# A change to a kernel

A Trainium2 kernel in Tile. Each change is traced through the code before it is run; then its result is given, and at the end why.

## The inputs

From the reference program:

~~~python
D_MODEL = 1024
BATCH = 1
SEQ = 256
DEPTH = 1
CONV_WIDTH = 512
CONV_KERNEL = 31
N_HEADS = 8
QK_NOPE_DIM = 64
QK_ROPE_DIM = 32
V_HEAD_DIM = 64
Q_LORA_RANK = 384
KV_LORA_RANK = 256
ROPE_THETA = 10000.0
Q_BLOCK = 128
QK_HEAD_DIM = QK_NOPE_DIM + QK_ROPE_DIM
MLA_WIDTH = N_HEADS * V_HEAD_DIM
D_FF = 2816
FFN_KERNEL = 3
N_BRANCHES = 2
NORM_EPS = 1e-6
IN_SPLITS = (2 * CONV_WIDTH, Q_LORA_RANK, KV_LORA_RANK, QK_ROPE_DIM, N_BRANCHES * D_MODEL)
D_IN = 2 * CONV_WIDTH + Q_LORA_RANK + KV_LORA_RANK + QK_ROPE_DIM + N_BRANCHES * D_MODEL
DEPTH_2 = 2
CHUNK = 64
RMS_EPS = 1e-6
POOL_WINDOWS = (2, 4, 8, 16)
N_POOL_GROUPS = len(POOL_WINDOWS)
POOL_WIDTH = D_MODEL // 2
POOL_GROUP = POOL_WIDTH // N_POOL_GROUPS
CONV_CH = D_MODEL // 2
CONV_K = 3
MIX_IN0 = POOL_WIDTH + 3 * CONV_CH
HEAD_DIM = 64
N_Q_HEADS = D_MODEL // HEAD_DIM
N_KV_HEADS = 2
Q_PER_KV = N_Q_HEADS // N_KV_HEADS
WINDOW = 128
WINDOW_CHUNKS = -(-WINDOW // CHUNK)
N_BUCKETS = 32
MAX_DISTANCE = 128
def setup_inputs(seed=0):
    out = dict(first_inputs(seed))
    for name, value in second_inputs(seed + 1).items():
        if name != "x":
            out[name + "_2"] = value
    return out
def setup_inputs(seed=0):
    import zlib
    import numpy as np
    out = dict(_drawn_inputs(seed))
    spreads = {}
    factors = {'conv_ln_b': 2.702,
     'q_norm_g': 8.0,
     'kv_norm_g': 3.246,
     'ev_norm_ffn_2': 3.09,
     'od_norm_mix_2': 3.952,
     'od_sinks_2': 64.0,
     'od_b_o_2': 10.242,
     'od_norm_ffn_2': 2.67,
     'final_norm_2': 23.222,
     'od_b_qkv_2': 3.76}
    for name, (base, spread) in spreads.items():
        noise = np.random.default_rng([zlib.crc32(name.encode()), seed]).standard_normal(out[name].shape)
        drawn = base * np.exp(spread * noise) if base else spread * noise
        out[name] = __import__('jax').numpy.asarray(drawn.astype(out[name].dtype))
    for name, factor in factors.items():
        out[name] = (out[name] * factor).astype(out[name].dtype)
    return out
~~~

## The kernel

This version passes the check below. Parts that the changes do not touch are left out, as marked.

~~~python
import math
from collections import deque
from contextlib import ExitStack
import numpy as np
import concourse.bass as bass
import concourse.bacc as bacc
import concourse.tile as tile
from concourse import mybir
from concourse.bass_utils import run_bass_kernel_spmd
F32 = mybir.dt.float32
F32R = mybir.dt.float32r
I32 = mybir.dt.int32
AF = mybir.ActivationFunctionType
ALU = mybir.AluOpType
AX = mybir.AxisListType
PSUM = bass.MemoryType.PSUM
T = 256
D = 1024
KD = 8
FF = 2816
KF = 22
FE = 3584
NE = 8
H1 = 8
EPS = 1e-6
BAND = 384
TWO_PI = 6.283185307179586
C1 = 6.28125
C2 = 0.0019350051879882812
C3 = TWO_PI - C1 - C2
NCAP = 128
EARLY = 0
MANUAL = False
N_MORE = 5
LEAD0 = 8
LEAD1 = 13
N_HALF = 5
AHEAD = 3
NBG = 5
PG = 8
HASTE = 300
CONV_FIRST = 15
BRIEF = {"late_xe", "late_h", "late_ht", "late_o", "hl", "bias", "xqh", "xql", "K", "Q", "gate", "V", "P", "cy", "csq"}
PLAIN = {("conv_in", 0), ("conv_in", 1)} | {("gates", i) for i in range(PG)}
N_MM = 5
N_RAW = 6
N_PAIR = 26
def _tiles(w, cols, k0=0, kn=None):
    kt = w.shape[0] // 128
    kn = kt if kn is None else kn
    v = w.reshape(kt, 128, w.shape[1])[k0:k0 + kn][:, :, cols]
    return np.ascontiguousarray(v.transpose(1, 0, 2)).reshape(128, -1)
def _span(a, n):
    return np.arange(a, a + n)
def _perm_heads():
    return np.concatenate([np.concatenate([_span(64 * i, 64), _span(64 * (8 + i), 64)]) for i in range(8)])
def _dense_chunks():
    out = []
    def full(name, tag, k, starts, n=256):
        for s in starts:
            out.append((name, tag, _span(s, n), 0, k))
    for a in (0, 512, 256, 768):
        full("w_in", "conv_in", 8, [a])
    kr = 1664
    swap = np.concatenate([_span(kr + 16, 16), _span(kr, 16)])
    rope = np.concatenate([_span(kr - 64, 64), _span(kr, 32), swap])
    qkv = np.concatenate([_span(1024, 640), rope])
    for i in range(3):
        out.append(("w_in", "lat", qkv[256 * i:256 * i + 256], 0, 8))
    full("w_in", "gates", 8, [1696 + 256 * i for i in range(EARLY)])
    for half in range(2):
        cols = []
        for h in range(4 * half, 4 * half + 4):
            b = 96 * h
            cols += [_span(b, 96), _span(b + 80, 16), _span(b + 64, 16)]
        out.append(("w_uq", "uq", np.concatenate(cols), 0, 3))
    kn = np.concatenate([_span(128 * h, 64) for h in range(8)])
    vn = kn + 64
    out.append(("w_ukv", "ukv", np.concatenate([kn, vn]), 0, 2))
    full("w_in", "gates", 8, [1696 + 256 * i for i in range(EARLY, 8)])
    full("w_conv_out", "conv_out", 4, [0, 512], 512)
    full("w_mla_out", "mla_out", 4, [0, 512], 512)
    full("w_out", "out1", 8, [0, 256, 512, 768])
    for i in range(11):
        full("w_ffn_up", "ffn1", 8, [256 * i, FF + 256 * i])
    def down(name, tag):
        for c in range(4):
            for k0, kn in ((0, 8), (8, 8), (16, 6)):
                out.append((name, tag, _span(256 * c, 256), k0, kn))
    down("w_ffn_down", "down1")
    full("ev_w_in_2", "ev_in", 8, [0, 256, 1024, 1536, 1280, 1792, 512, 768])
    full("ev_w_out_2", "ev_out", 8, [0, 256, 512, 768])
    for i in range(11):
        full("ev_ffn_gate_2", "ffn2", 8, [256 * i])
        full("ev_ffn_up_2", "ffn2", 8, [256 * i])
    down("ev_ffn_down_2", "down2")
    out.append(("od_w_qkv_2", "kv", _span(1024, 256), 0, 8))
    q = _perm_heads()
    for i in range(4):
        out.append(("od_w_qkv_2", "q", q[256 * i:256 * i + 256], 0, 8))
    full("od_w_o_2", "od_out", 8, [0, 256, 512, 768])
    return out
CHUNKS = _dense_chunks()
SIZES = [len(c[2]) * c[4] for c in CHUNKS]
STARTS = np.concatenate([[0], np.cumsum(SIZES)]).astype(np.int64) * 128
_VECS = [
    ("norm1_g", 8), ("conv_dw_w", 124), ("conv_dw_b", 4), ("conv_ln_g", 4), ("conv_ln_b", 4),
    ("b_conv_out", 8), ("q_norm_g", 3), ("kv_norm_g", 2), ("norm2_g", 8), ("ffn_dw_w", 132),
    ("ffn_dw_b", 44), ("norm_f_g", 8), ("ev_norm_mix_2", 8), ("ev_pool_scale_2", 4),
    ("ev_conv_w_2", 12), ("ev_norm_ffn_2", 8), ("od_norm_mix_2", 8), ("b_q", 8), ("b_kv", 2),
    ("od_b_o_2", 8), ("od_norm_ffn_2", 8), ("od_router_2", 64), ("trig", 3), ("count", 64),
]
POFF = {}
NP = 0
for _n, _c in _VECS:
    POFF[_n] = (NP, _c)
    NP += _c
def _vec(a):
    a = np.asarray(a)
    a = a.reshape(-1, a.shape[-1])
    r, c = a.shape
    return np.ascontiguousarray(a.reshape(r, c // 128, 128).transpose(2, 1, 0)).reshape(128, -1)
def _trig_columns():
    inv = (1.0 / (np.float32(10000.0) ** (np.arange(0, 32, 2, dtype=np.float32) / np.float32(32)))).astype(np.float32)
    p = np.arange(128)
    freq = inv[p % 16]
    turn = np.where(p < 96, 0.25, np.where(p < 112, 0.5, 0.0)).astype(np.float32)
    phase = (turn.astype(np.float64) * TWO_PI).astype(np.float32)
    return np.stack([freq, turn, phase], 1).astype(np.float32)
def _counts():
    t = np.arange(16, dtype=np.float32) + 1
    rows = [np.float32(1.0) / np.minimum(t, np.float32(w)) for w in (2, 4, 8, 16)]
    return np.broadcast_to(np.concatenate(rows).astype(np.float32), (128, 64))
def _buckets():
    nb, ex = 16, 8
    rel = np.arange(BAND) - 255
    n = np.abs(rel)
    nf = np.maximum(n, 1).astype(np.float32)
    large = ex + (np.log(nf / np.float32(ex)) / np.float32(math.log(128 / ex)) * np.float32(nb - ex)).astype(np.int32)
    large = np.minimum(large, nb - 1)
    b = np.where(rel > 0, nb, 0) + np.where(n < ex, n, large)
    return (np.arange(32)[:, None] == b[None, :]).astype(np.float32)
def _at(j, part):
    if part == 4:
        return 6 * j + 8 if j < 6 else 40
    return part + (6 * j - 2 if j else 0)
def _square_consts():
    i = np.eye(128, dtype=np.float32)
    u = np.triu(np.ones((128, 128), np.float32), 1)
    j = np.broadcast_to(np.arange(128, dtype=np.float32), (128, 128))
    return np.concatenate([i, u, j], 1)
def _layout(a):
    g = {n: np.asarray(v) for n, v in a.items()}
    for n, v in g.items():
        if n not in ("x", "positions", "rel_bias_2", "norm_f_g", "final_norm_2"):
            g[n] = v[0]
    wd = np.empty(int(STARTS[-1]), np.float32)
    for (name, _, cols, k0, kn), s, z in zip(CHUNKS, STARTS, SIZES):
        wd[s:s + 128 * z] = _tiles(g[name], cols, k0, kn).reshape(-1)
    o = np.ascontiguousarray(g["od_w_o_2"][_perm_heads()])
    for i, c in enumerate(CHUNKS):
        if c[1] == "od_out":
            wd[STARTS[i]:STARTS[i + 1]] = _tiles(o, c[2]).reshape(-1)
# ... lines 164 to 176 left out
    for n, (s, c) in POFF.items():
        pv[:, s:s + c] = g[n] if n in ("trig", "count") else _vec(g[n])
    return {
        "x_t": np.ascontiguousarray(g["x"][0].reshape(T, 8, 128).transpose(2, 1, 0)).reshape(128, 2048),
# ... lines 181 to 187 left out
class Stream:
    def __init__(self, k, srcs, plain):
        self.k, self.srcs, self.plain, self.wide, self.lead = k, srcs, plain, None, LEAD0
        self.loaded = self.split = self.used = 0
        self.halves = [(i, q) for i, (_, n) in enumerate(srcs) for q in range(1 if i in plain else -(-n // 1024))]
        self.raw, self.parts = {}, {}
    def load(self, upto):
        nc = self.k.nc
        while self.loaded < min(upto, len(self.srcs)):
            i = self.loaded
            ap, n = self.srcs[i]
            more = self.wide is not None and (i - self.wide) % (N_RAW + N_MORE) < N_MORE
            t = (self.k.more if more else self.k.raw).tile([128, 2048], F32, name="raw")
            nc.sync.dma_start(t[:, :n], ap)
            self.raw[i] = t
            self.loaded += 1
    def halve(self):
# ... lines 205 to 213 left out
        hi = self.k.whi.tile([128, 1024], F32R, name="whi")
        lo = self.k.wlo.tile([128, 1024], F32R, name="wlo")
# ... lines 216 to 218 left out
        self.parts.setdefault(i, []).append((hi, lo, n))
    def next(self, kn, held=0):
        i = self.used
        self.load(i + self.lead)
        while self.split < len(self.halves) and (self.halves[self.split][0] <= i or self.ahead(i) < min(AHEAD, N_HALF - 2 - held)):
            self.halve()
        self.used += 1
        cols = self.srcs[i][1] // kn
        out = []
        for hi, lo, n in self.parts.pop(i):
            out += [(hi[:, c:c + cols], lo if lo is None else lo[:, c:c + cols]) for c in range(0, n, cols)]
        return out
    def ahead(self, i):
        return sum(len(v) for j, v in self.parts.items() if j > i)
class Act:
    def __init__(self, tiles):
        self.p = tiles
    def __getitem__(self, i):
        return self.p[i // 2][:, i % 2]
class Body:
    def __init__(self, tc, ctx, aps, dbg=None, stop=None):
        self.tc, self.nc, self.ctx, self.a, self.dbg_aps, self.stop = tc, tc.nc, ctx, aps, dbg or {}, stop
        self.bg = deque()
    def dbg(self, name, act, n=128):
        if name in self.dbg_aps:
            for i, t in enumerate(act.p):
                t = t if t.dtype == F32 else t.bitcast(F32)
                self.nc.gpsimd.dma_start(self.dbg_aps[name][:n, 2 * i:2 * i + 2], t[:n])
    def par(self, name, i=0, n=1):
        s, _ = POFF[name]
        return self.vecs[:, s + i:s + i + n]
    def pair(self, name, dt=F32, shape=(128, 2, 256)):
        return (self.bp if name in BRIEF and self.bp else self.pp).tile(list(shape), dt, name=name, tag="pair")
    def act(self, name, n, dt=F32):
        return Act([self.pair(name, dt) for _ in range(n // 2)])
    def parts(self, name, n=8):
        return self.act(name + "h", n, F32R), self.act(name + "l", n, F32R)
    def row(self, name, shape=(128, 256), dt=F32):
        return self.rp.tile(list(shape), dt, name=name, tag="row")
    def small(self, name, n):
        return self.sm.tile([128, n], F32, name=name, tag=f"s{n}")
    def bank(self, shape=(128, 2, 256), name="mm", bufs=N_MM):
        return self.ps.tile(list(shape), F32, name=name, bufs=bufs)
    def aux(self, shape=(128, 2, 256)):
        return self.bank(shape, "aux", 8 - N_MM)
    def run_bg(self, n=1):
        for _ in range(n):
            while self.bg:
                g = self.bg[0]
                if next(g, "end") == "end":
                    self.bg.popleft()
                    continue
                self.bg.rotate(-1)
                break
    def drain_bg(self):
        while self.bg:
            self.run_bg()
    def mm(self, out, a, b, start, stop):
        self.nc.tensor.matmul(out, a, b, start=start, stop=stop, skip_group_check=True)
    def next(self, kn, held=0):
        self.w = self.st.next(kn, held)
    def mm3(self, ps, kn, nf, x, k0=0, first=True, last=True, c0=0):
        for k, (hi, lo) in enumerate(self.w):
            xh, xl = (None, None) if lo is None else (x[0][k0 + k], x[1][k0 + k])
            for f in range(nf):
                cs = slice(c0 + 128 * f, c0 + 128 * f + 128)
                if lo is None:
                    self.mm(ps[:, f], hi[:, cs], x[2][k0 + k], first and k == 0 and f == 0, last and k == kn - 1)
                    continue
                self.mm(ps[:, f], hi[:, cs], xh, first and k == 0 and f == 0, False)
                self.mm(ps[:, f], hi[:, cs], xl, False, False)
                self.mm(ps[:, f], lo[:, cs], xh, False, last and k == kn - 1)
    def dense(self, x, kn=8, c0=0, new=True, k0=0):
        if new:
            self.next(kn)
        ps = self.bank()
        self.mm3(ps, kn, 2, x, k0, c0=c0)
        return ps
    def halve(self, h, l, src, scale=None):
        nc = self.nc
        if scale is None:
            nc.scalar.activation(h, src, AF.Copy)
            nc.vector.tensor_sub(l, src, h.bitcast(F32))
        else:
            nc.scalar.activation(h, src, AF.Identity, scale=scale)
            nc.vector.scalar_tensor_tensor(l, src, scale, h.bitcast(F32), op0=ALU.mult, op1=ALU.subtract)
    def halve_scaled(self, dst, j, src, name):
        for f in range(2):
            self.halve(dst[0][2 * j + f], dst[1][2 * j + f], src[:, f], self.par(name, 2 * j + f))
    def stat(self):
        return {"acc": self.pair("acc"), "n": 0}
    def stat_add(self, s, v):
        nc = self.nc
        if s["n"] == 0:
            nc.scalar.activation(s["acc"], v, AF.Square)
        else:
            sq = self.pair("sq")
            nc.scalar.activation(sq, v, AF.Square)
            nc.vector.tensor_add(s["acc"], s["acc"], sq)
        s["n"] += 1
    def total(self, tiles):
        ps = self.aux()
        for i, t in enumerate(tiles):
            self.mm(ps[:, 0], self.ones, t, i == 0, i == len(tiles) - 1)
        return ps[:, 0]
    def inv_rms(self, name, ps, n):
        r = self.row(name)
        self.nc.scalar.activation(r, ps, AF.Sqrt, scale=1.0 / n, bias=self.eps)
        self.nc.vector.reciprocal(r, r)
        return r
    def stat_rms(self, name, s, n=D):
        return self.inv_rms(name, self.total([s["acc"][:, 0], s["acc"][:, 1]]), n)
    def both(self, t):
        return t[:, None, :].to_broadcast([128, 2, 256])
    def body(self):
        tc, nc, ctx, a = self.tc, self.nc, self.ctx, self.a
        self.n_raw = N_RAW
        pool = lambda n, b, **kw: ctx.enter_context(tc.tile_pool(name=n, bufs=b, **kw))
        self.cp = pool("cp", 1)
        self.raw, self.whi, self.wlo = pool("rawp", self.n_raw), pool("whip", N_HALF), pool("wlop", N_HALF)
        self.sm, self.rp, self.pp = pool("sm", 8), pool("rp", 8), pool("pp", N_PAIR)
        self.brief = ExitStack()
        self.bp = self.brief.enter_context(tc.tile_pool(name="bp", bufs=4 * N_MORE))
        self.ps = pool("psp", 1, space=PSUM)
        self.dram = pool("dramp", 1, space=bass.MemoryType.DRAM)
        if MANUAL:
            ctx.enter_context(tc.manual_schedule())
        else:
            ctx.enter_context(tc.manual_schedule(engines={mybir.EngineType.SP}))
        wd, we = a["w_dense"], a["w_exp"]
# ... lines 349 to 354 left out
        self.vecs = self.cp.tile([128, NP], F32, name="vecs")
# ... lines 356 to 358 left out
        self.sq = self.cp.tile([128, 384], F32, name="squares")
        nc.gpsimd.dma_start(self.sq, a["squares"])
        self.ident, self.upper, self.iota = (self.sq[:, 128 * i:128 * i + 128] for i in range(3))
        self.ones = self.cp.tile([128, 128], F32, name="ones")
        nc.vector.memset(self.ones, 1.0)
        self.eps = self.cp.tile([128, 1], F32, name="eps")
        nc.vector.memset(self.eps, EPS)
        self.st.load(3)
        self.identr = self.cp.tile([128, 128], F32R, name="identr")
# ... lines 368 to 389 left out
    def trig(self):
        nc = self.nc
        pi = self.row("posi", dt=I32)
        nc.gpsimd.dma_start(pi, self.a["pos"].partition_broadcast(128).rearrange("p a t -> p (a t)"))
        self.tg = self.row("trig")
        ang, n = self.tg, self.row("turns")
        nc.vector.tensor_copy(n, pi)
        nc.vector.tensor_scalar(ang, n, self.par("trig", 0), None, op0=ALU.mult)
# ... lines 398 to 405 left out
    def block1(self):
        nc = self.nc
        u = self.cp.tile([128, 4, 286], F32, name="wide")
# ... lines 409 to 411 left out
        for i in range(2):
            x = self.xn if i else self.xg
            val, gate, z = self.dense(x), self.dense(x), self.pair("z")
            y = u[:, 2 * i:2 * i + 2, 15:271]
            if i == 0:
                nc.vector.tensor_mul(y, val, self.both(self.rstd))
                nc.vector.tensor_mul(z, gate, self.both(self.rstd))
                val, gate = y, z
            nc.scalar.activation(z, gate, AF.Sigmoid)
            nc.vector.tensor_mul(y, val, z)
        lat = self.act("lat", 6)
        kr, t = self.pair("kr"), self.pair("krt")
        for i in range(3):
            p = self.dense(self.xn)
            if i < 2:
                nc.scalar.activation(lat.p[i], p, AF.Copy)
            else:
                nc.scalar.activation(lat[4], p[:, 0], AF.Copy)
                nc.vector.tensor_mul(t[64:96, 0], p[64:96, 1], self.tg[64:96])
                nc.vector.tensor_mul(t[64:96, 1], p[96:, 1], self.tg[96:])
            self.run_bg(2)
        self.K, self.Q = self.act("K", 8), self.act("Q", 8)
# ... lines 434 to 437 left out
        for name, a, b, n in (("q", 0, 3, 384), ("kv", 3, 5, 256)):
# ... lines 439 to 442 left out
            for k in range(a, b):
                nc.vector.scalar_tensor_tensor(lat[k], lat[k], self.par(name + "_norm_g", k - a), r,
                                               op0=ALU.mult, op1=ALU.mult)
                self.halve(lp[0][k], lp[1][k], lat[k])
        gates = self.act("gate", 16)
        self.gate_i = 0
        def gate():
            p = self.dense(self.xn)
            nc.scalar.activation(gates.p[self.gate_i], p, AF.Copy)
            self.gate_i += 1
            self.run_bg(NBG)
        for _ in range(EARLY):
            gate()
        cb = self.both(self.tg)
        for half in range(2):
# ... lines 458 to 472 left out
        V = []
        for b in range(2):
            p = self.bank((128, 512))
            ts = slice(128 * b, 128 * b + 128)
            for k in range(2):
# ... lines 478 to 481 left out
                self.mm(p, kh, lo, False, k == 1)
            V.append(self.pair("V", shape=(128, 512)))
            nc.scalar.activation(V[b], p, AF.Copy)
        self.dbg("Q", self.Q, 96)
# ... lines 486 to 488 left out
        for _ in range(CONV_FIRST):
            next(conv)
        self.bg.append(conv)
        self.bg.append(self.mla(V, o))
        for _ in range(EARLY, 8):
            gate()
        self.drain_bg()
        self.dbg("ch", self.conv[0])
# ... lines 497 to 514 left out
        self.dbg("x1", self.x)
    def project(self, y, gname, bias=None):
        s, xn = self.stat(), self.parts("xn")
        for j in range(4):
            self.residual(j, self.dense(y), s, xn, gname, bias)
        self.rstd, self.xn = self.stat_rms("rstd", s), xn
    def residual(self, j, ps, s, xn, gname, bias=None):
        nc = self.nc
        x = self.x.p[j]
        if bias is None:
            nc.vector.tensor_add(x, ps, x)
        else:
            for f in range(2):
                nc.vector.scalar_tensor_tensor(x[:, f], ps[:, f], self.par(bias, 2 * j + f), x[:, f],
                                               op0=ALU.add, op1=ALU.add)
        self.stat_add(s, x)
        if xn is not None:
            self.halve_scaled(xn, j, x, gname)
    def conv31(self, u):
        nc = self.nc
        y = self.act("cy", 4)
        n = 0
        for c in range(4):
            w = lambda j: self.par("conv_dw_w", 31 * c + j)
            nc.vector.tensor_scalar(y[c], u[:, c, 0:256], w(0), self.par("conv_dw_b", c), op0=ALU.mult, op1=ALU.add)
            for j in range(1, 31):
                nc.vector.scalar_tensor_tensor(y[c], u[:, c, j:j + 256], w(j), y[c], op0=ALU.mult, op1=ALU.add)
                n += 1
                if n % 4 == 0:
                    yield
        mu = self.row("mu")
        nc.scalar.activation(mu, self.total([y[c] for c in range(4)]), AF.Copy, scale=1.0 / 512)
        yield
        for p in y.p:
            nc.vector.tensor_sub(p, p, self.both(mu))
        sq = self.act("csq", 4)
        for p, q in zip(y.p, sq.p):
            nc.scalar.activation(q, p, AF.Square)
# ... lines 553 to 558 left out
        for c in range(4):
            nc.scalar.activation(y[c], y[c], AF.Silu, scale=self.par("conv_ln_g", c), bias=self.par("conv_ln_b", c))
        yield
        for i in range(2):
            self.halve(self.conv[0].p[i], self.conv[1].p[i], y.p[i])
    def mla(self, V, o):
        nc = self.nc
        scale = 96.0 ** -0.5
        P, PT = {}, {}
        po = None
        def scores(h):
# ... lines 570 to 576 left out
            for q in range(2):
                self.last_exp = nc.scalar.activation(p[:, q], ps[:, q], AF.Exp, bias=mx[:, q:q + 1], scale=scale,
                                                     accum_out=mx[:, 2 + q:3 + q])
            nc.vector.reciprocal(mx[:, 2:], mx[:, 2:])
# ... lines 581 to 583 left out
        def turn(h):
            ps = self.aux()
            for k in range(2):
                for q in range(2):
                    nc.tensor.transpose(ps[:, k, 128 * q:128 * q + 128], P[h][:, q, 128 * k:128 * k + 128], self.ident)
            t = self.pair("PT")
            nc.scalar.activation(t, ps, AF.Copy)
            PT[h] = t
# ... lines 592 to 608 left out
    def ffn_mul(self, g, u):
        h, l = self.pair("hh", F32R), self.pair("hl", F32R)
        self.nc.vector.tensor_mul(g, g, u)
        self.halve(h, l, g)
        self.hid[0].p.append(h)
        self.hid[1].p.append(l)
    def down(self, done):
        for j in range(4):
            ps = self.bank()
            for k0, kn in ((0, 8), (8, 8), (16, 6)):
                self.next(kn)
                self.mm3(ps, kn, 2, self.hid, k0, k0 == 0, k0 == 16)
            done(j, ps)
    def ffn1(self):
# ... lines 623 to 625 left out
        for i in range(11):
            ys = []
            for part in range(2):
# ... lines 629 to 631 left out
                for f in range(2):
                    t = 22 * part + 2 * i + f
                    w = lambda j: self.par("ffn_dw_w", 3 * t + j)
                    nc.scalar.activation(y[:, f], z[:, f], AF.Identity, scale=w(1), bias=self.par("ffn_dw_b", t))
                    nc.vector.scalar_tensor_tensor(y[:, f, 1:], z[:, f, :255], w(0), y[:, f, 1:],
                                                   op0=ALU.mult, op1=ALU.add)
# ... lines 638 to 645 left out
        def done(j, ps):
            self.residual(j, ps, s, None, None)
            for f in (2 * j, 2 * j + 1):
                nc.scalar.activation(x2[f], self.x[f], AF.Identity, scale=self.par("norm_f_g", f))
            self.halve_scaled(xn, j, x2.p[j], "ev_norm_mix_2")
            self.stat_add(s2, x2.p[j])
        self.down(done)
        r1 = self.stat_rms("rf", s)
        t = self.row("ms")
        nc.vector.tensor_mul(t, self.total([s2["acc"][:, 0], s2["acc"][:, 1]]), r1)
        nc.vector.tensor_mul(t, t, r1)
# ... lines 657 to 662 left out
    def even(self):
        nc = self.nc
        rb = self.both(self.rstd)
        pw = self.pair("poolw", shape=(128, 4, 128))
        nc.gpsimd.dma_start(pw, self.a["pool_w"].rearrange("p (g c) -> p g c", g=4))
        u = self.wide
        nc.gpsimd.memset(u[:, :, :16], 0.0)
        ping = [self.cp.tile([128, 272], F32, name=f"ping{i}") for i in range(2)]
# ... lines 671 to 676 left out
        def pool():
            for g in range(4):
                ug = u[:, g, :272]
                for n in range(g + 1):
                    src, d = (ping[(n + 1) % 2] if n else ug), ping[n % 2]
                    nc.vector.tensor_add(d[:, 16:], src[:, 16:], src[:, 16 - (1 << n):272 - (1 << n)])
                yield
                t = self.row("pl")
                nc.vector.scalar_tensor_tensor(t, d[:, 16:], 0.5 ** (g + 1), ug[:, 16:],
                                               op0=ALU.mult, op1=ALU.subtract)
# ... lines 687 to 734 left out
    def bias_table(self):
        nc = self.nc
        oh, rb = self.pair("buckets", shape=(32, BAND)), self.row("relb", (32, 16))
        nc.gpsimd.dma_start(oh, self.a["buckets"])
        nc.gpsimd.dma_start(rb, self.a["rel_bias"])
        ps = self.aux((128, BAND))
        self.mm(ps[:16], rb, oh, True, True)
        t = self.pair("band", shape=(16, BAND))
        nc.scalar.activation(t, ps[:16], AF.Copy)
        self.skew = self.dram.tile([16, 128 * BAND], F32, name="skew")
        nc.gpsimd.dma_start(self.skew.rearrange("h (q r) -> h q r", q=128),
                            t[:, None, :].to_broadcast([16, 128, BAND]))
    def bias_load(self):
        nc = self.nc
        self.bias = Act([self.pair("bias") for _ in range(8)])
        for i, t in enumerate(self.bias.p):
            src = bass.AP(tensor=self.skew.tensor, offset=self.skew.offset + 2 * i * 128 * BAND + 127,
                          ap=[[BAND - 1, 128], [128 * BAND, 2], [1, 256]])
            nc.gpsimd.dma_start(t, src)
            nc.gpsimd.memset(t[:64, :, 192:], -1e30)
            nc.gpsimd.memset(t[64:, :, :64], -1e30)
    def odd(self):
# ... lines 757 to 759 left out
        nc.gpsimd.dma_start(self.sinks, self.a["sinks"].partition_broadcast(128).rearrange("p a t -> p (a t)"))
        gw = self.pair("gw", shape=(128, 8, 8))
        nc.vector.tensor_mul(gw, self.par("od_router_2", 0, 64).rearrange("p (k e) -> p k e", e=NE),
                             self.par("od_norm_ffn_2", 0, 8)[:, :, None].to_broadcast([128, 8, 8]))
        kv, z = self.pair("kv"), self.pair("z")
        nc.vector.tensor_mul(z, self.dense(self.xn), rb)
        for f in range(2):
            nc.scalar.activation(kv[:, f], z[:, f], AF.Identity, bias=self.par("b_kv", f))
        ps = self.aux((128, 2, 128))
        for b in range(2):
            nc.tensor.transpose(ps[:, b], kv[:, 1, 128 * b:128 * b + 128], self.ident)
        V = self.row("V2", (128, 2, 128))
# ... lines 772 to 774 left out
        self.Q = Act([])
        live = []
        def step():
            for g in live[::-1]:
                if next(g, "end") == "end":
                    live.remove(g)
        for j in range(4):
            p, z, q = self.dense(self.xn), self.pair("z"), self.pair("q")
            nc.vector.tensor_mul(z, p, rb)
            for f in range(2):
                nc.scalar.activation(q[:, f], z[:, f], AF.Identity, bias=self.par("b_q", 2 * j + f))
            self.Q.p.append(q)
            for i in (2 * j, 2 * j + 1):
# ... lines 788 to 794 left out
        self.more = self.brief.enter_context(self.tc.tile_pool(name="more", bufs=N_MORE, reuse_waits="tile"))
        self.st.wide, self.st.lead = self.st.loaded, LEAD1
        s = self.stat()
        self.x0 = [[self.pair("x0", shape=(128, 512)) for _ in range(2)] for _ in range(2)]
        self.xt = [[self.pair("xt", shape=(128, 512)) for _ in range(2)] for _ in range(2)]
        self.low = self.small("low", 8)
        nc.vector.tensor_scalar(self.low, self.iota[:, :NE], -8.0, None, op0=ALU.add)
        lg = self.aux((128, 2, 8))
        self.ex = {}
        for j in range(4):
            ps = self.dense(o)
            with self.tc.high_priority(offset=HASTE):
# ... lines 807 to 822 left out
                if j == 3:
                    place()
                    S = self.slots(0)
# ... lines 826 to 831 left out
    def attend(self, i, kv, V, o):
        nc = self.nc
        s1, s0 = self.pair("s1"), self.row("s0", (128, 2, 128))
        for g in range(2):
            h, r = 8 * g + i, slice(64 * g, 64 * g + 64)
            ps = self.aux((128, BAND))
            self.mm(ps[:, :256], self.Q[i][r, 128:], kv[r, 0], True, True)
            self.mm(ps[:, 256:], self.Q[i][r, :128], kv[r, 0, :128], True, True)
            nc.vector.scalar_tensor_tensor(s1[:, g], ps[:, :256], 0.125, self.bias[h], op0=ALU.mult, op1=ALU.add)
            nc.vector.scalar_tensor_tensor(s0[:, g], ps[:, 256:], 0.125, self.bias[h][:, 128:], op0=ALU.mult, op1=ALU.add)
        m = self.small("m", 16)
        mx, nm, sm, se = (m[:, 4 * n:4 * n + 4].rearrange("p (b g) -> p b g", b=2) for n in range(4))
# ... lines 844 to 849 left out
        for b, s in ((0, s0), (1, s1)):
            for g in range(2):
                nc.scalar.activation(s[:, g], s[:, g], AF.Exp, bias=nm[:, b, g:g + 1], accum_out=sm[:, b, g:g + 1])
        nc.scalar.activation(se, se, AF.Exp)
        nc.vector.tensor_add(sm, sm, se)
# ... lines 855 to 860 left out
        for g in range(2):
            ps = self.aux((128, BAND))
            for n, t in enumerate((s0[:, g], s1[:, g, :128], s1[:, g, 128:])):
                nc.tensor.transpose(ps[:, 128 * n:128 * n + 128], t, self.ident)
            pt.append(self.pair("pt", shape=(128, BAND)))
            nc.scalar.activation(pt[g], ps, AF.Copy)
        yield
        ps = self.aux((128, 256))
        for g in range(2):
            r = slice(64 * g, 64 * g + 64)
            self.mm(ps[r], V[:, 0, r], pt[g][:, :256], True, False)
            self.mm(ps[r, 128:], V[:, 1, r], pt[g][:, 256:], False, True)
        self.halve(o[0][i], o[1][i], ps)
    def rank(self, lg):
        nc = self.nc
        sm = lambda n: self.cp.tile([128, 2, NE], F32, name=n)
        l, c, sel = sm("l"), sm("c"), sm("sel")
        oh1, oh2 = self.oh = sm("oh1"), sm("oh2")
        m = self.tops = self.cp.tile([128, 5, 2], F32, name="tops")
        up = lambda t: t[:, :, None].to_broadcast([128, 2, NE])
        io = self.iota[:, None, :NE].to_broadcast([128, 2, NE])
        low = self.low[:, None, :].to_broadcast([128, 2, NE])
        nc.vector.tensor_copy(l, lg)
        def top(oh, mx, at):
            nc.vector.tensor_reduce(mx, l, axis=AX.X, op=ALU.max)
            nc.vector.tensor_tensor(c, l, up(mx), op=ALU.is_equal)
            nc.vector.scalar_tensor_tensor(c, c, -8.0, io, op0=ALU.mult, op1=ALU.add)
            nc.vector.tensor_reduce(at, c, axis=AX.X, op=ALU.min)
            nc.vector.tensor_tensor(oh, low, up(at), op=ALU.is_equal)
        top(oh1, m[:, 0], m[:, 2])
        nc.vector.scalar_tensor_tensor(l, oh1, -3e38, l, op0=ALU.mult, op1=ALU.add)
        top(oh2, m[:, 1], m[:, 2])
        nc.vector.tensor_add(sel, oh1, oh2)
        pc = self.aux((128, 3, NE))
        self.mm(pc[:, 0], self.upper, sel[:, 0], True, True)
        self.mm(pc[:, 1], self.upper, sel[:, 1], True, False)
        self.mm(pc[:, 1], self.ones, sel[:, 0], False, True)
        self.place = sm("place")
        def place():
            nc.vector.scalar_tensor_tensor(self.place, pc[:, :2], 1.0, sel, op0=ALU.add, op1=ALU.mult)
            nc.vector.tensor_scalar(self.place, self.place, -1.0, None, op0=ALU.add)
            self.sel = sel
        return place
    def weigh(self, s):
        nc = self.nc
        oh1, oh2 = self.oh
        m = self.tops
        up = lambda t: t[:, :, None].to_broadcast([128, 2, NE])
        ps = self.aux((128, 2, 2))
        for b in range(2):
            for f in range(2):
                self.mm(ps[:, b], s["acc"][:, f, 128 * b:128 * b + 128], self.ones[:, :2], f == 0, f == 1)
        rs = self.small("rs", 2)
        nc.scalar.activation(rs, ps[:, :, 0], AF.Sqrt, scale=1.0 / D, bias=self.eps)
        nc.vector.reciprocal(rs, rs)
        w1, w2 = m[:, 3], m[:, 4]
        nc.vector.tensor_sub(m[:, 2], m[:, 1], m[:, 0])
        nc.vector.tensor_mul(m[:, 2], m[:, 2], rs)
        nc.scalar.activation(w2, m[:, 2], AF.Exp)
        nc.vector.tensor_scalar(w1, w2, 1.0, None, op0=ALU.add)
        nc.vector.reciprocal(w1, w1)
        nc.vector.tensor_mul(w2, w2, w1)
        self.scal = self.cp.tile([128, 2, NE, 2], F32, name="scal")
        nc.vector.tensor_copy(self.scal[:, :, :, 1], up(rs))
        nc.vector.tensor_mul(oh1, oh1, up(w1))
        nc.vector.tensor_mul(oh2, oh2, up(w2))
        nc.vector.tensor_add(self.scal[:, :, :, 0], oh1, oh2)
    def slots(self, e):
        S = self.row("S", (128, 2, NCAP))
        for b in range(2):
            self.nc.vector.tensor_scalar(S[:, b], self.iota, self.place[:, b, e:e + 1], None, op0=ALU.is_equal)
        return S
    def weights(self, e, S, xe):
        nc = self.nc
        S_t = self.row("St", (128, T), F32R)
        ps = self.aux((128, 258))
        for b in range(2):
            self.mm(ps[:, 256:], S[:, b], self.scal[:, b, e], b == 0, b == 1)
        for b in range(2):
            nc.tensor.transpose(ps[:, 128 * b:128 * b + 128], S[:, b], self.ident)
        cs = self.small("cs", 2)
        nc.vector.tensor_copy(cs, ps[:, 256:])
        nc.scalar.activation(S_t, ps[:, :256], AF.Copy)
        self.ex[e] = {"St": S_t, "cw": cs[:, 0:1], "rs": cs[:, 1:2], "x": xe}
    def feats(self, e, S):
        xe = [[self.pair("xe" + n, F32R, (128, 4, NCAP)) for _ in range(2)] for n in "hl"]
        for i in range(4):
            ps = self.aux((128, 2, NCAP))
            h, ks = i // 2, (2 * i % 4, 2 * i % 4 + 1)
            for k in ks:
                for b in range(2):
                    self.mm(ps[:, k % 2], self.x0[b][h][:, 128 * k:128 * k + 128], S[:, b], b == 0, b == 1)
            for k in ks:
                self.halve(xe[0][h][:, k], xe[1][h][:, k], ps[:, k % 2], self.par("od_norm_ffn_2", 4 * h + k))
        return xe
    def gather(self, e):
        S = self.slots(e)
        yield
        xe = self.feats(e, S)
        yield
        self.weights(e, S, xe)
    def wide_mm(self, ps, x):
        for h in range(2):
            self.next(4)
            for k, (hi, lo) in enumerate(self.w):
                xh, xl = x[0][h][:, k], x[1][h][:, k]
                self.mm(ps, xh, hi, h + k == 0, False)
                self.mm(ps, xl, hi, False, False)
                self.mm(ps, xh, lo, False, h + k == 4)
    def expert(self, e, before):
        nc = self.nc
        x = self.ex[e]
        out = [self.bank((128, 512)) for _ in range(2)]
        def turn(h):
            ps = self.aux((128, 4, NCAP))
            for k in range(4):
                nc.tensor.transpose(ps[:, k], h[:, 128 * k:128 * k + 128], self.ident)
            t = [self.pair("ht" + n, F32R, (128, 4, NCAP)) for n in "hl"]
            self.halve(t[0], t[1], ps)
            return t
        def down(j, t):
            ws = []
            for n in range(2):
                self.next(2, 2 * n if j == 6 else 0)
                ws += self.w
                if j < 6:
                    for c in range(2):
                        half(j, t, ws, c, (2 * n, 2 * n + 1))
            if j == 6:
                for c in range(2):
                    half(j, t, ws, c, range(4))
        def half(j, t, ws, c, fs):
            cs = slice(512 * c, 512 * c + 512)
            for f in fs:
                hh, hl, (hi, lo) = t[0][:, f], t[1][:, f], ws[f]
                self.mm(out[c], hh, hi[:, cs], j + f == 0, False)
                self.mm(out[c], hl, hi[:, cs], False, False)
                self.mm(out[c], hh, lo[:, cs], False, j == 6 and f == 3)
        h = None
        for j in range(8):
            if j < 7:
                g = self.bank((128, 512))
                self.wide_mm(g, x["x"])
            if j == 0:
                before()
            if h is not None:
                t = turn(h)
            if j < 7:
                u = self.bank((128, 512))
                self.wide_mm(u, x["x"])
                h = self.pair("h", shape=(128, 512))
                nc.scalar.activation(h, g, AF.Silu, scale=x["rs"])
                nc.vector.scalar_tensor_tensor(h, u, x["rs"], h, op0=ALU.mult, op1=ALU.mult)
            if j:
                down(j - 1, t)
            self.run_bg()
        o = []
        for c in range(2):
            o.append([self.pair("o" + n, F32R, (128, 512)) for n in "hl"])
            self.halve(o[c][0], o[c][1], out[c], x["cw"])
        return x["St"], o, e == 0
    def scatter(self, S_t, o, first, after=lambda b, c: None):
        for c in range(2):
            for b in range(2):
                ps = self.aux((128, 512))
                st = S_t[:, 128 * b:128 * b + 128]
                self.mm(ps, st, o[c][0], True, False)
                self.mm(ps, st, o[c][1], False, True)
                self.nc.vector.tensor_add(self.xt[b][c], ps, (self.x0 if first else self.xt)[b][c])
                after(b, c)
    def count(self):
        nc = self.nc
        pc = self.aux((128, NE))
        for b in range(2):
            self.mm(pc, self.ones, self.sel[:, b], b == 0, b == 1)
        most, top = self.small("most", 1), self.cp.tile([128, 1], I32, name="topi")
        nc.vector.tensor_reduce(most, pc, axis=AX.X, op=ALU.max)
        nc.vector.tensor_copy(top, most)
        self.late = self.cp.tile([128, 2, NE], F32, name="late")
        nc.vector.tensor_scalar(self.late, self.place, -float(NCAP), None, op0=ALU.add)
        self.most = nc.values_load(top[0:1, 0:1], min_val=0, max_val=T,
                                   skip_runtime_bounds_check_because="a count of tokens")
    def overflow(self):
        self.brief.close()
        self.bp = self.ctx.enter_context(self.tc.tile_pool(name="late", bufs=4 * N_MORE, reuse_waits="tile"))
        with self.tc.If(self.most > NCAP):
            last = None
            for e in range(NE):
                last = self.late_expert(e, last)
    def late_expert(self, e, last):
        nc = self.nc
        we = self.a["w_exp"]
        def chunk(i, k):
            t = self.raw.tile([128, 2048], F32, name="raw")
            nc.sync.dma_start(t, we[e, i])
            return t.rearrange("p (k c) -> p k c", k=k)
        S, S_t = self.row("S", (128, 2, NCAP)), self.row("St", (128, T))
        with self.tc.issue_after(last.ins) if last else ExitStack():
            for b in range(2):
                nc.vector.tensor_scalar(S[:, b], self.iota, self.late[:, b, e:e + 1], None, op0=ALU.is_equal)
        ps = self.aux((128, 258))
        for b in range(2):
            nc.tensor.transpose(ps[:, 128 * b:128 * b + 128], S[:, b], self.ident)
        for b in range(2):
            self.mm(ps[:, 256:], S[:, b], self.scal[:, b, e], b == 0, b == 1)
        nc.scalar.activation(S_t, ps[:, :256], AF.Copy)
        cs = self.small("cs", 2)
        nc.vector.tensor_copy(cs, ps[:, 256:])
        xe = []
        for h in range(2):
            ps = self.aux((128, 4, NCAP))
            xe.append(self.pair("late_xe", shape=(128, 4, NCAP)))
            for k in range(4):
                for b in range(2):
                    self.mm(ps[:, k], self.x0[b][h][:, 128 * k:128 * k + 128], S[:, b], b == 0, b == 1)
                nc.scalar.activation(xe[h][:, k], ps[:, k], AF.Identity, scale=self.par("od_norm_ffn_2", 4 * h + k))
        out = [self.bank((128, 512)) for _ in range(2)]
        for j in range(7):
            gu = []
            for part in range(2):
                ps = self.bank((128, 512))
                for h in range(2):
                    w = chunk(_at(j, 2 * part) + h, 4)
                    for k in range(4):
                        self.mm(ps, xe[h][:, k], w[:, k], h + k == 0, h + k == 4)
                gu.append(ps)
            t = self.pair("late_h", shape=(128, 512))
            nc.scalar.activation(t, gu[0], AF.Silu, scale=cs[:, 1:2])
            nc.vector.scalar_tensor_tensor(t, gu[1], cs[:, 1:2], t, op0=ALU.mult, op1=ALU.mult)
            ps = self.aux((128, 4, NCAP))
            for k in range(4):
                nc.tensor.transpose(ps[:, k], t[:, 128 * k:128 * k + 128], self.ident)
            ht = self.pair("late_ht", shape=(128, 4, NCAP))
            nc.scalar.activation(ht, ps, AF.Copy)
            for f in range(4):
                if f % 2 == 0:
                    w = chunk(_at(j, 4) + f // 2, 2)
                for c in range(2):
                    self.mm(out[c], ht[:, f], w[:, f % 2, 512 * c:512 * c + 512], j + f == 0, j + f == 9)
        for c in range(2):
            o = self.pair("late_o", shape=(128, 512))
            nc.scalar.activation(o, out[c], AF.Copy, scale=cs[:, 0:1])
            for b in range(2):
                py = self.aux((128, 512))
                self.mm(py, S_t[:, 128 * b:128 * b + 128], o, True, True)
                last = nc.vector.tensor_add(self.xt[b][c], py, self.xt[b][c])
        return last
    def moe(self):
        nc = self.nc
        last = None
        for e in range(NE):
            if e + 1 < NE:
                self.bg.append(self.gather(e + 1))
            if e == 1:
                self.count()
            last_out = last
            last = self.expert(e, lambda: last_out and self.scatter(*last_out))
            self.drain_bg()
        fin = [self.pair("final", shape=(128, 512)) for _ in range(2)]
        for c in range(2):
            nc.gpsimd.dma_start(fin[c], self.a["final"][:, 512 * c:512 * c + 512].partition_broadcast(128)
                                .rearrange("p a t -> p (a t)"))
        ss, y = self.small("ss", 4), {}
        def after(b, c):
            sq = self.pair("sq", shape=(128, 512))
            nc.scalar.activation(sq, self.xt[b][c], AF.Square, accum_out=ss[:, 2 * b + c:2 * b + c + 1])
            y[b, c] = self.pair("y", shape=(128, 512))
            nc.vector.tensor_mul(y[b, c], self.xt[b][c], fin[c])
        self.scatter(*last)
        self.overflow()
        for b in range(2):
            for c in range(2): after(b,c)
        r = self.small("r", 2)
        v = ss.rearrange("p (b c) -> p b c", c=2)
        nc.vector.tensor_add(r, v[:, :, 0], v[:, :, 1])
        nc.scalar.activation(r, r, AF.Sqrt, scale=1.0 / D, bias=self.eps)
        nc.vector.reciprocal(r, r)
        for b in range(2):
            for c in range(2):
                t = y[b, c]
                if c:
                    nc.scalar.activation(t, t, AF.Copy, scale=r[:, b:b + 1])
                else:
                    nc.vector.tensor_scalar(t, t, r[:, b:b + 1], None, op0=ALU.mult)
                (nc.scalar if c else nc.sync).dma_start(
                    self.a["out"][0, 128 * b:128 * b + 128, 512 * c:512 * c + 512], t)
def _program(tc, aps, dbg=None, stop=None):
    with ExitStack() as ctx:
        Body(tc, ctx, aps, dbg, stop).body()
def kernel(**inputs):
    arrays = _layout(inputs)
    nc = bacc.Bacc("TRN2", target_bir_lowering=False, num_devices=1)
    aps = {n: nc.dram_tensor(n, v.shape, mybir.dt.from_np(v.dtype), kind="ExternalInput").ap()
           for n, v in arrays.items()}
    aps["out"] = nc.dram_tensor("out", (1, T, D), F32, kind="ExternalOutput").ap()
    with tile.TileContext(nc) as tc:
        _program(tc, aps)
    r = run_bass_kernel_spmd(nc, [arrays], core_ids=[0])
    return r.results[0]["out"]
~~~

## The check

Each version is built for the chip and then run in the instruction-level simulator with its race detector on. The run must end, and the outputs must be finite and agree with the reference within bounds. A version can fail by a data race, a semaphore race, a deadlock, NaN or inf, wrong values, a read of memory that it has not written, or a refusal by the build. The simulator fills memory that was never written with NaN and refuses most reads of bytes that still belong to an earlier tile. Tile gives a tile its slot at its first write; tiles of one tag take their slots in the order in which the code first writes them, while other ready work may be reordered; a deadlock over slots is found when the kernel is built. The race detector takes semaphore waits and drains, with what follows from them, as order. Queue order serves between TensorE's matmuls and transposes, except in the row-tile case below; on another engine it does not order a compute instruction's write after an earlier compute instruction's read, whatever the distance. It also counts as data races, when nothing orders them, two engines on one PSUM bank and 32-partition quadrant, reads included; two matmuls from different row tiles of one tiling mode into one bank and quadrant; and two Pool instructions in which different Q7 cores both read or both write the same 16 partitions, the cores being counted from each operand's start partition. A wait on an engine's compute instruction covers its earlier compute instructions. Most reads of SBUF or PSUM bytes last written under another tensor's name are refused, padding included.

## Change 1, to the kernel above

~~~diff
--- before.py
+++ after.py
@@ -981,12 +981,12 @@
         def down(j, t):
             ws = []
             for n in range(2):
-                self.next(2, 2 * n if j == 6 else 0)
+                self.next(2, 2 * n if j + e == 13 else 0)
                 ws += self.w
-                if j < 6:
+                if j + e < 13:
                     for c in range(2):
                         half(j, t, ws, c, (2 * n, 2 * n + 1))
-            if j == 6:
+            if j + e == 13:
                 for c in range(2):
                     half(j, t, ws, c, range(4))
         def half(j, t, ws, c, fs):
@@ -1120,16 +1120,14 @@
         for c in range(2):
             nc.gpsimd.dma_start(fin[c], self.a["final"][:, 512 * c:512 * c + 512].partition_broadcast(128)
                                 .rearrange("p a t -> p (a t)"))
+        self.overflow()
         ss, y = self.small("ss", 4), {}
         def after(b, c):
             sq = self.pair("sq", shape=(128, 512))
             nc.scalar.activation(sq, self.xt[b][c], AF.Square, accum_out=ss[:, 2 * b + c:2 * b + c + 1])
             y[b, c] = self.pair("y", shape=(128, 512))
             nc.vector.tensor_mul(y[b, c], self.xt[b][c], fin[c])
-        self.scatter(*last)
-        self.overflow()
-        for b in range(2):
-            for c in range(2): after(b,c)
+        self.scatter(*last, after)
         r = self.small("r", 2)
         v = ss.rearrange("p (b c) -> p b c", c=2)
         nc.vector.tensor_add(r, v[:, :, 0], v[:, :, 1])
~~~

### Trace

1. The diff, hunk by hunk.
- Hunk 1, `down` in `expert`: `j == 6` becomes `j + e == 13` and `j < 6` becomes `j + e < 13`. It touches `held` of `self.next`, the order of matmuls into `out[0]` and `out[1]` (PSUM tag `mm`), and the `whi`/`wlo` slots.
- Hunk 2, `moe`: `self.overflow()` moves ahead of the last `scatter`, and `after` becomes that scatter's callback. It touches `xt[b][c]`, `ss`, `y`, `sq`, the pools `brief`/`late`, and the tags `row`, `pair`, `aux`, `mm`.

2. Hunk 1, loops by hand. j runs 0..6 in `down` and e runs 0..7, so j + e = 13 only at e = 7, j = 6, which keeps the old path. For e = 0..6 and j = 6, n = 0 runs f = 0, 1 for c = 0, 1, then n = 1 runs f = 2, 3. `ws[f]` exists, since `ws += self.w` adds two entries per n before `half`. This is the path of j < 6.

3. Do the accumulation flags survive? `start` is `j + f == 0`, once per bank, and `out[0]`, `out[1]` are separate [128, 512] fp32 banks. `stop` is `j == 6 and f == 3`, still the last matmul of each bank. Per bank the order of f stays 0, 1, 2, 3, so the sums are the same. Slots: a 2048-wide chunk gives two halves; with `held` 0 the look-ahead is min(3, 5 − 2 − 0) = 3, so 2 + 3 = 5 = `N_HALF`. Chunk n = 0 is fully read before the second `next`. No sixth slot is asked for.

4. Hunk 2, order of sums when the `If` runs. `late_expert` does `tensor_add(self.xt[b][c], py, self.xt[b][c])`. `xt` is first written by the scatter with `first` true, issued in `before()` of expert 1. After expert 7, `xt` holds x0 plus experts 0..6. The late terms are added next, then expert 7 in the final scatter with `first` false. Only the order of additions changes, a rounding difference.

5. Does `after` see the finished tile? In `scatter`, `after(b, c)` follows the `tensor_add` into `xt[b][c]`, for (c, b) = (0,0), (0,1), (1,0), (1,1). Each tile gets one add, its last write. `ss[:, 2*b+c]` covers columns 0, 2, 1, 3, all written before `v` is read. The ScalarE read of `xt` after the VectorE write is a traced dependency on a pool tile, for which Tile emits the wait. `fin[c]` is loaded earlier under its own name.

6. What now stays live across the `If` block, which is scheduled as one unit? New: `o[0]`, `o[1]` (four `pair` tiles `oh`/`ol`) and expert 7's `St` (tag `row`).
- `pair` in `pp`: `oh` and `ol` are not in `BRIEF`, so they sit in `pp`. Counting printed names, x0 (4), xt (4), fin (2), o (4) make 14 of 26. Inside the block `late_xe`, `late_h`, `late_ht`, `late_o` are in `BRIEF` and go to `late`, so nothing there waits on `pp`. `self.brief.close()` frees none of the o tiles.
- `row`, 8 slots: the held `St` leaves 7. Each late expert takes `S` and `St`; `S` is free after the `xe` matmuls, `St` after the `py` matmuls. At most a few are live, and `issue_after(last.ins)` holds the next expert's `S` back. No cycle through the held tile, unless earlier rows stay live; none is read in `moe` except `S` and `St`.

7. PSUM. Expert 7's `out` banks are released by `self.halve(o[c][0], o[c][1], out[c], x["cw"])`, before the block and independent of it. The late expert needs out (2) + gu (2) = 4 of 5 `mm` banks. The final scatter's `aux` tiles are first written after the block. Each takes its own bank: TensorE writes it, then VectorE reads it under Tile's wait.

8. Small tiles. `ss` (tag `s4`) is written after the block as before. Expert 7's `cs` is last read in the `halve` before the block, so the eight late `cs` tiles rotate through 8 slots. After the block `sq` and `y` add up to 8 pair tiles: 14 + 8 = 22 ≤ 26, and `sq` is not in `BRIEF`.

9. Neighbours. On VectorE the `tensor_mul` into `y` follows the add into `xt[b][c]`, a same-engine read after write. The Trainium skill, "VectorE: DVE Perf Modes", warns that the drain does not make this safe; the access is on a tracked tile outside any critical section, so Tile places the semaphore. `odd` is partly left out, so pair tiles still live from it are not counted.

10. Weighing. Hunk 1 reorders matmuls without changing flags or slot demand. The riskiest new access is the final scatter's read of `o` and `St` across the `If`; it is closed by `pair()` routing `oh`/`ol` to `pp` and by the row count. A slot deadlock remains possible but is not shown. The version is expected to pass.

Verdict before the run: it passes the check (chance of passing: 85 in 100).

### Result

The version deadlocked.

~~~text
DeadlockException: Deadlock detected!
Tile S_17020 (needed by I-17019, BassTileConditionalBlock from kernel.py::1046) is waiting for a slot of tag 'row' of pool 'rp' (bufs=8); only 1 of that tag's slots is held (by St_15345), but this control-flow block can't start until as many are free as its body uses.
If the tiles on a line above must be live at the same time, raise bufs= for their tag or give some of them another tag.
  line 1154, in kernel: with tile.TileContext(nc) as tc:
~~~

## Trying a fix

The message says that the conditional block cannot start: its body needs slots of tag `row`, pool `rp`, 8 in all, and `St_15345` holds one. `late_expert` makes `S` and `St` with `row` for each of 8 experts, 16 tiles, so the block needs all 8 slots free at its start. The held tile is expert 7's `S_t` from `weights`, read last by `self.scatter(*last, after)`. The added early `self.overflow()` puts the block before that read: the block waits for the slot, and the slot's release lies behind the block. Step 6 counted only tiles live at one moment. A repair must keep the block's demand off `row`. The `late` pool suits: opened for the block, with 20 slots that nothing else printed holds, so it needs no new space.

~~~diff
--- before.py
+++ after.py
@@ -41,5 +41,5 @@
 HASTE = 300
 CONV_FIRST = 15
-BRIEF = {"late_xe", "late_h", "late_ht", "late_o", "hl", "bias", "xqh", "xql", "K", "Q", "gate", "V", "P", "cy", "csq"}
+BRIEF = {"late_S", "late_St", "late_xe", "late_h", "late_ht", "late_o", "hl", "bias", "xqh", "xql", "K", "Q", "gate", "V", "P", "cy", "csq"}
 PLAIN = {("conv_in", 0), ("conv_in", 1)} | {("gates", i) for i in range(PG)}
 N_MM = 5
@@ -1055,5 +1055,5 @@
             nc.sync.dma_start(t, we[e, i])
             return t.rearrange("p (k c) -> p k c", k=k)
-        S, S_t = self.row("S", (128, 2, NCAP)), self.row("St", (128, T))
+        S, S_t = self.pair("late_S", shape=(128, 2, NCAP)), self.pair("late_St", shape=(128, T))
         with self.tc.issue_after(last.ins) if last else ExitStack():
             for b in range(2):
~~~

The block then asks for no `row` slot, so expert 7's `St` may stay until the final scatter. Each late expert takes 20 tiles of `late` instead of 18, few live together, and the 1 KiB tiles fit its 2 KiB slots. The other tags of the block, `s2`, `mm`, `aux` and `raw`, have no printed tile read on both sides of it. The remaining risk is a left-out holder or a second fault in the moved order; both look small. Chance of passing: 86 in 100.

The patched version passed the check.

The run confirms that the build can place the block once its body takes no `row` tile. Nothing printed tells whether the inputs make `self.most > NCAP` true, so the pass need not have executed the body; the patched version was not run on a chip. The patch cures the fault for the check and gives up no part of the change: both hunks stay, though neither was tested alone. `late_S` and `late_St` now use 2 KiB slots for 1 KiB of data. The block's demand need not leave `row`, as the "must" above has it: moving the `S_t` of `weights` off that tag would take away the held slot instead, which was not tried.

## Why change 1 failed

The rule is the message's own: a control-flow block "can't start until as many are free as its body uses". Where the body uses every slot of a tag, as it does with `row` here, no tile of that tag that the body does not use may wait for a reader behind the block. Before the change `self.scatter(*last)` stood ahead of `self.overflow()`, so the last read of `S_t` came first and its slot was free when the block began.

On a chip. The build stops while the instructions are being ordered, so no program exists and nothing reaches a chip.

The trace in hindsight. Step 6 went wrong. It named the right tile, expert 7's `St`, then closed it: "the held `St` leaves 7 ... At most a few are live ... No cycle through the held tile". It assumed without checking that an `If` needs only as many free slots as its peak of live tiles, as straight-line code does, although it had called the block "scheduled as one unit". Multiplying the two `self.row` calls by `range(NE)` would have given the demand.

Step 7 ("4 of 5 `mm` banks") used the same liveness test. Step 7's 4 banks are a peak, not the block's demand: the body takes 16 `mm` tiles per expert, so the block needs all 5 banks free. They are free because expert 7's `out` banks are released before the block, as the step says, and no printed `mm` tile is kept for a reader after it. Step 8 argues in that way for the `cs` tag, and holds. Step 7's "Each takes its own bank" is true only of tiles live together: the final scatter makes four `aux` tiles for 8 − 5 = 3 banks, so one bank is used again.

Step 10's "closed by ... the row count" fails with step 6. Hunk 1 of the change remains in the patched version, which passed, and no second fault showed.

To carry over. When a change leaves a tile's last reader behind a control-flow block, such as a `tc.If`, or adds tiles to the body of such a block, list every pool tag that the body allocates and check whether a tile of that tag is held across the block. For a held tile that the body itself does not use, compare the free slots at entry with the body's total allocations of that tag, up to `bufs`, not with its peak of live tiles.
